# Two-layer transformer with differential, grouped-query and windowed attention and routed experts

A Trainium2 kernel in raw Bass, and a series of changes to it. Each change is traced through the code, then its result is given.

The kernel runs two layers over 256 context and 512 grid tokens held in `X` as six tiles of 128 rows, and writes the grid tokens out. Layer 0 uses a two-map attention phase `PA` and a grouped-query phase `PBB`; layer 1 uses the windowed phase `PN`; each layer ends with a projection, a router and 32 experts with overflow blocks. The five engines run separate programs that meet only at semaphores, and counts carry the iteration `i`, the unit `u` and a phase or layer offset. Within attention the tensor engine writes scores into banks of `PB`, the vector engine takes maxima, the scalar engine applies the exponential, and transposed probabilities pass through banks 4 and 5. Most SBUF scratch is a view of `BIG`, `HT` or `OO`, so reuse of bytes also rests on semaphore waits.

## The inputs

The reference program's inputs, by name, type and shape:

~~~text
x: float32 [1, 512, 1024]
c: float32 [1, 1024]
ctx: float32 [1, 256, 1024]
c_ctx: float32 [1024]
w_mod: float32 [2, 1024, 6144]
b_mod: float32 [2, 6144]
ln_g: float32 [2, 2, 1024]
ln_b: float32 [2, 2, 1024]
w_in_even: float32 [1, 1024, 2304]
w_out_even: float32 [1, 1024, 1024]
diff_lam: float32 [1, 4, 64]
diff_subln_g: float32 [1, 128]
gqa_qk_g: float32 [1, 2, 64]
w_in_odd: float32 [1, 1024, 3072]
w_out_odd: float32 [1, 1024, 1024]
na_rpb: float32 [1, 16, 15, 31]
router_g: float32 [2, 1024, 4]
router_e: float32 [2, 1024, 32]
w1: float32 [2, 32, 1024, 512]
w3: float32 [2, 32, 1024, 512]
w2: float32 [2, 32, 512, 1024]
~~~

## The kernel

This version passes the check below. Parts that the changes do not touch are left out, as marked.

~~~python
import math
from contextlib import ExitStack
import concourse.bass as bass
from concourse import mybir
P = 128
D = 1024
KT = D // P
SEQ, CTX = 512, 256
NTOK = CTX + SEQ
NT = NTOK // P
NCT = CTX // P
DEPTH = 2
MOE_TOK = [NTOK, SEQ]
GRID_W, ROWS_N, WIN_W = 64, SEQ // 64, 16
RPB_H, RPB_W = 15, 31
HD = 64
NE, NG, EPG = 32, 4, 8
DE = 512
EVEN_IN, ODD_IN = 2304, 3072
ALPHA = (2.0 * DEPTH) ** 0.25
LAM_INIT = 0.8 - 0.6 * math.exp(0.0)
EPS = 1e-6
BIG_NEG = -1.0e30
CAP = 96
MUL = (1 << 16) // CAP + 1
assert all((r * MUL) >> 16 == r // CAP for r in range(NTOK))
NOV = (2 * NTOK - 1) // CAP
NB = NE + NOV
EMPTY = 1 << 20
C_ID, C_TRI, C_ONE, C_IOTA, C_PRIO, C_PRIO4, C_TOK, C_MASK = 0, 128, 256, 384, 416, 448, 452, 458
C_W = 458 + 34
SLOT = 12288
# ... lines 33 to 38 left out
    def __init__(self, eng, sem):
        self.eng, self.sem, self.base, self.n = eng, sem, 0, 0
    def did(self, ins):
        ins.then_inc(self.sem, 1)
        self.n += 1
    def settle(self):
        self.eng.wait_ge(self.sem, self.base + self.n)
    def then(self, ins):
        self.did(ins)
        self.settle()
    def enter(self, i, per):
        self.outer, self.per = self.base + self.n, per
        self.base, self.n = self.outer + i * per, 0
    def leave(self, count):
        assert self.n == self.per, (self.n, self.per)
        self.base, self.n = self.outer + count * self.per, 0
def build(nc, A, out):
    f32, i32 = mybir.dt.float32, mybir.dt.int32
    ALU, ACT, AX = mybir.AluOpType, mybir.ActivationFunctionType, mybir.AxisListType
    ds = bass.ds
    ctx = ExitStack()
    def dram(name, shape, dt=f32):
        return nc.dram_tensor(name, shape, dt).ap()
# ... lines 62 to 65 left out
    RPB = RPB_H * RPB_W
    LR = 16 * RPB
    SKEW = LR + 7 * RPB_W + 15 + 32
    skew_d = dram("rpb_skewed", [P * SKEW + 64])
    with ctx:
        def sb(name, shape, dt=f32):
            return ctx.enter_context(nc.sbuf_tensor(name, shape, dt))
        sems = {}
        def S(name):
            if name not in sems:
                sems[name] = ctx.enter_context(nc.semaphore(name))
            return sems[name]
        X = sb("X", [P, NT, D])
        HT = sb("HT", [P, KT, NTOK])
        OO = sb("OO", [P, NT, D])
        ROWS = sb("ROWS", [P, 8, D])
        BIG = sb("BIG", [P, 2 * SLOT])
        CO = sb("CO", [P, C_W])
        TOKI = sb("TOKI", [P, 2, NT], i32)
        SC = sb("SC", [P, KT, 2])
        MT = sb("MT", [P, DEPTH, 2, 48])
        RW = sb("RW", [P, KT, NG + NE])
        LG = sb("LG", [P, NT, NG + NE])
        SUBG = sb("SUBG", [P, P])
        LAM = sb("LAM", [P, 4])
        NMX = sb("NMX", [P, 4, 4])
        SUM = sb("SUM", [P, 4, 4])
        RCP = sb("RCP", [P, 4, 4])
        MS = sb("MS", [P, 16])
        SUBMS = sb("SUBMS", [P, 2, 4])
        BN = sb("BN", [P, 2, 6])
        MV = sb("MV", [P, 4])
        MHALF = sb("MHALF", [P, 8])
        GATE = sb("GATE", [P, 2, NT])
        ADI = sb("ADI", [P, 2, NT], i32)
        RJ = sb("RJ", [P, NT + 1, NE], i32)
        IX = sb("IX", [P, 2], i32)
        IY = sb("IY", [P, 2], i32)
        OVI = sb("OVI", [1, DEPTH, 20], i32)
        IDX = sb("IDX", [P, NB], i32)
        IDT = sb("IDT", [P, NB], i32)
        PB = ctx.enter_context(nc.psum_tensor("PB", [P, 8, 512], f32))
        PF = PB[:, :, :].rearrange("p b n -> p (b n)")
        HF = HT[:, :, :].rearrange("p k n -> p (k n)")
        OF = OO[:, :, :].rearrange("p k n -> p (k n)")
# ... lines 111 to 118 left out
        WM = [BIG[:, 4096 * u:4096 * (u + 1)].rearrange("p (k n) -> p k n", k=KT) for u in range(3)]
        BM = [HF[0:2, :], ROWS[0:2, 0:6, :].rearrange("p a n -> p (a n)")]
        CROW = OF[0:2 * KT, 1056:1184]
        LMV = OF[:, 544:800].rearrange("p (a n) -> p a n", a=4)
        LMT = OF[:, 800:928].rearrange("p (a n) -> p a n", a=2)
        QG = OF[:, 928:1056].rearrange("p (a n) -> p a n", a=2)
        QT = BIG[:, Q0:Q0 + 1536].rearrange("p (s n) -> p s n", s=2)
        KTr, V = BIG[:, K0:K0 + 768], BIG[:, V0:V0 + 768].rearrange("p (t n) -> p t n", t=NT)
        BV = BIG[:, BV0:BV0 + 768].rearrange("p (t n) -> p t n", t=NT)
        BK = BIG[:, P0 + 1536:P0 + 3072].rearrange("p (s n) -> p s n", s=2)
        QQ = BIG[:, 0:3072].rearrange("p (i n) -> p i n", i=4)
        QC = BIG[:, RS0:RS0 + 768]
        WQ = BIG[:, WC0 + 3072:WC0 + 7168].rearrange("p (k n) -> p k n", k=KT)
        PR = BIG[:, P0:P0 + 3072].rearrange("p (u m n) -> p u m n", u=2, m=2)
        PT = BIG[:, PT0:PT0 + 1536].rearrange("p (u j n) -> p u j n", u=2, j=6)
        RS = BIG[:, RS0:RS0 + 512].rearrange("p (u n) -> p u n", u=2)
        RT = BIG[:, RT0:RT0 + 512].rearrange("p (u n) -> p u n", u=2)
        RO = BIG[:, RO0:RO0 + 512].rearrange("p (u n) -> p u n", u=2)
        RSW, RTW, ROW = (BIG[:, RS0 + 1024 * a:RS0 + 1024 * (a + 1)].rearrange("p (u n) -> p u n", u=2) for a in range(3))
        PR1 = BIG[:, P0:P0 + 1536].rearrange("p (u n) -> p u n", u=2)
        PR4 = BIG[:, P0:P0 + 2048].rearrange("p (u n) -> p u n", u=4)
        WC = [BIG[:, WC0 + 3072 * u:WC0 + 3072 * (u + 1)].rearrange("p (k n) -> p k n", k=KT) for u in range(2)]
        WO = [BIG[:, WO0 + 4096 * n:WO0 + 4096 * (n + 1)].rearrange("p (k n) -> p k n", k=KT) for n in range(2)]
        TAB = BIG[:, TA0:TA0 + 2304].rearrange("p (a t s n) -> p a t s n", a=3, t=NT, s=2)
        RAW = BIG[:, 9216:9216 + 2 * 256].rearrange("p (s n) -> p s n", s=2)
        GT = BIG[:, 9728:9728 + 2048].rearrange("p (s a n) -> p s a n", s=2, a=2)
        H2T = BIG[:, H2T0:H2T0 + 2048].rearrange("p (u k n) -> p u k n", u=2, k=KT)
        TMP = BIG[:, TMP0:TMP0 + 1024]
        SQ = BIG[:, TMP0 + 1024:TMP0 + 1536].rearrange("p (h n) -> p h n", h=4)
# ... lines 148 to 150 left out
        XG = [HF[:, 1024 * u:1024 * (u + 1)] for u in range(2)]
        XT = [HF[:, 2048 + 768 * u:2048 + 768 * (u + 1)].rearrange("p (k n) -> p k n", k=KT) for u in range(2)]
        SG = [HF[:, 3584 + 384 * u:3584 + 384 * (u + 1)].rearrange("p (k n) -> p k n", k=4) for u in range(2)]
        HX = [HF[:, 4352 + 384 * u:4352 + 384 * (u + 1)].rearrange("p (k n) -> p k n", k=4) for u in range(2)]
        YS = [OF[:, 1024 * u:1024 * (u + 1)] for u in range(2)]
        YG = [OF[:, 2048 * (u + 1):2048 * (u + 2)].rearrange("p (k n) -> p k n", k=2) for u in range(2)]
        def grid(n, w=NE):
            return OF[:, 2048 + 192 * n:2048 + 192 * n + NT * w].rearrange("p (t e) -> p t e", t=NT)
        ROW_G, ROW_SC, ROW_SH, ROW_LG, ROW_LB = 0, 2, 4, 6, 7
# ... lines 160 to 165 left out
        CREDIT = dict(y_a=1, y_d=1)
        def wait(eng, what, l, n):
            eng.wait_ge(S(what), n + l * LAYER0.get(what, 0) + CREDIT.get(what, 0))
        def lone_wait(eng, sem, n):
            eng.wait_ge(sem, n)
            eng.nop(nofuse=True)
# ... lines 172 to 179 left out
        def m_of(t):
            return 1 if t < NCT else 0
        def mod_row(l, part, m):
            return mod_d[l][48 * m + 8 * part:48 * m + 8 * part + 8, :].rearrange("j n -> (j n)").partition_broadcast(P)
        PIECES = [(NCT, slice(0, 64), 0), (NCT, slice(64, P), GRID_W - 8)] + [
            (NCT + j, slice(0, P), 16 * j - 8) for j in range(1, 4)]
        def cols(rows, col, part):
            n = (part.stop - part.start) // ROWS_N
            return rows.rearrange("(r c) d -> c r d", c=GRID_W)[col:col + n, :, :]
        def edge(a):
            return a.rearrange("p (a n) -> p a n", n=64)[:, 0:8:7, :]
        tiles_of = [list(range(NT)), list(range(NCT, NT))]
        MOE_TILES = tiles_of
        PER_MAP = ("scores", "max", "exp")
        UNIT_STEPS = PER_MAP + ("probs_T", "pt_a", "pt_d", "o", "o_out")
        class Phase:
            def __init__(self, name, iters, units, maps, local):
                self.name, self.iters, self.units, self.maps, self.local = name, iters, units, maps, local
                self.nu = len(units)
                self.ahead = 2 if local else 1
                self.rs, self.rt, self.ro = (RSW, RTW, ROW) if name in ("kv", "q0") else (RS, RT, RO)
                self.before = dict.fromkeys(UNIT_STEPS, 0)
            def s(self, what):
                return S(f"att_{what}" if what in UNIT_STEPS else f"{self.name}_{what}")
            def wait(self, eng, what, n):
                eng.wait_ge(self.s(what), n + (self.before[what] if what in UNIT_STEPS else 0))
            def after(self, other):
                for w in UNIT_STEPS:
                    self.before[w] = other.before[w] + other.iters * other.nu * (other.maps if w in PER_MAP else 1)
                return self
            def nk(self, t):
                return CTX if (t < NCT) else NTOK
            def jt(self, t):
                if self.local:
                    return ([2, 5, 0, 1] if t == NCT else [t - 1, t, 0, 1]), 4
                return ([0, 1], 1) if t < NCT else ([0, 1, 2, 3, 4, 5], 4)
            def region(self, u, m):
                if self.local:
                    return u % 4
                return 2 * m if self.maps == 2 else 2 * (u % 2)
        PA = Phase("a0", 4, [(t, 0) for t in range(NT)], 2, False)
        PBB = Phase("b0", 4, [(t, s) for s in range(2) for t in range(NT)], 1, False).after(PA)
        KV, QP = Phase("kv", 1, [], 1, False), Phase("q0", 1, [], 1, False)
        PN = Phase("n1", 8, [(t, s) for s in range(2) for t in range(NCT, NT)], 1, True).after(PBB)
        block = ctx.enter_context(nc.Block())
        @block.sync
        def _(sp):
            for l in range(DEPTH):
                wm = A["w_mod"][l].rearrange("(k p) n -> p k n", p=P)
                for i_ in ([None] if l else [0, None]):
                    if i_ == 0:
                        for u in range(3):
                            sp.dma_start(WM[u], wm[:, :, 512 * u:512 * (u + 1)]).then_inc(S(f"wmod_loaded{u}"), 16)
                        continue
                    lo = 0 if l else 1
                    with sp.Fori(lo, 4) as i:
                        for u in range(3):
                            sp.wait_ge(S("wmod_used"), 12 * l + i * 3 + (u - 2))
                            sp.dma_start(WM[u], wm[:, :, ds(i * 1536 + 512 * u, 512)]).then_inc(S(f"wmod_loaded{u}"), 16)
            def head_weights(ph, src, parts, cols):
                with sp.Fori(0, ph.iters // 2) as i2:
                    for b in range(2):
                        i = i2 * 2 + b
                        ph.wait(sp, "w_free", i + 1)
# ... lines 244 to 257 left out
                def load(e, u, up, down):
                    sp.dma_start(W1[u], w1[e]).then_inc(up, 16)
                    sp.dma_start(W3[u], w3[e]).then_inc(up, 16)
                    return down
# ... lines 262 to 277 left out
            wd = A["w_in_odd"][0].rearrange("(k p) n -> p k n", p=P)
            head_weights(PA, we, [(0, 128, 0, 128), (128, 128, 512, 128), (256, 128, 1024, 128)], 384)
            sp.wait_ge(S("a0_w_free"), 6)
            sp.dma_start(WC[0][:, :, 0:256], we[:, :, 2048:2304]).then_inc(S("kv_loaded"), 16)
# ... lines 282 to 289 left out
            for n, t in enumerate(tiles_of[1]):
                wait(sp, "x_new", 1, n + 1)
                for t_, half, col in PIECES:
                    if t_ == t:
                        sp.dma_start(cols(out[0], col, half), X[half, t, :]).then_inc(S("stored"), 16)
            sp.wait_ge(S("stored"), 16 * len(PIECES))
        @block.tensor
        def _(pe):
            mm = nc.tensor.matmul
            tr = nc.tensor.transpose
            pe.wait_ge(S("const_loaded"), 16)
            pe.wait_ge(S("c_loaded"), 32)
            tr(PB[:, 7, 0:2 * KT], CROW, ident[0:2 * KT, 0:2 * KT]).then_inc(S("c_T"), 1)
            pe.wait_ge(S("silu_c"), 1)
# ... lines 304 to 316 left out
            def stage_a(l):
                for n, t in enumerate(range(NT)):
                    if l == 0:
                        if t < NCT:
                            pe.wait_ge(S("ctx_loaded"), 16)
                        else:
                            pe.wait_ge(S("x_loaded"), 16 * len(PIECES))
                    else:
                        pe.wait_ge(S("x_new"), n + 1)
# ... lines 326 to 331 left out
            def project_rows(ph, i, w, width, trs):
                def mms(t):
                    if t >= 2:
                        ph.wait(pe, "pj_out", 6 * i + t - 1)
                    for k in range(KT):
                        last = mm(PB[:, 6 + t % 2, 0:width], HT[:, k, P * t:P * (t + 1)], w[:, k, 0:width],
                                  start=k == 0, stop=k == KT - 1)
                    last.then_inc(ph.s("pj"), 1)
                def trans(t):
                    ph.wait(pe, "rope", 6 * i + t + 1)
                    if t >= 2:
                        ph.wait(pe, "qk_out", 6 * i + t - 1)
                    for n in range(trs):
                        last = tr(PB[:, 4 + t % 2, P * n:P * (n + 1)], ph.ro[:, t % 2, P * n:P * (n + 1)], ident)
                    last.then_inc(ph.s("qk_T"), 1)
                for t in range(NT):
                    mms(t)
                    if t:
                        trans(t - 1)
                trans(NT - 1)
            def attention(ph, i, keys, v, q=None):
                def scores(u):
                    t, s = ph.units[u]
                    if ph.maps == 2 and u >= 1:
                        ph.wait(pe, "exp", (ph.nu * i + u) * 2)
                    if ph.local and u >= 4:
                        ph.wait(pe, "max", ph.nu * i + u - 3)
                    if ph.maps == 1 and not ph.local and u >= 2:
                        ph.wait(pe, "exp", ph.nu * i + u - 1)
                    for m in range(ph.maps):
                        r = ph.region(u, m)
                        qt = (q if q is not None else QT[:, m if ph.maps == 2 else s, :])[:, P * (t - (NCT if ph.local else 0)):][:, 0:P]
                        kt = keys if q is None else keys[:, s, :]
                        if ph.local:
                            a, b = (j - NCT for j in ph.jt(t)[0][0:2])
                            mm(PB[:, r, 0:P], qt, kt[:, CTX + P * a:CTX + P * (a + 1)], start=True, stop=True)
                            mm(PB[:, r, P:2 * P], qt, kt[:, CTX + P * b:CTX + P * (b + 1)], start=True, stop=True)
                            last = mm(PB[:, r, 256:512], qt, kt[:, 0:CTX], start=True, stop=True)
                        elif t < NCT:
                            last = mm(PB[:, r, 0:256], qt, kt[:, 0:CTX], start=True, stop=True)
                        else:
                            mm(PB[:, r, 0:512], qt, kt[:, 0:512], start=True, stop=True)
                            last = mm(PB[:, r + 1, 0:256], qt, kt[:, 512:NTOK], start=True, stop=True)
                        last.then_inc(ph.s("scores"), 1)
                def trans(u):
                    t, s = ph.units[u]
                    g = ph.nu * i + u
                    ph.wait(pe, "probs" if ph.maps == 2 else "exp", g + 1)
                    if ph.local and u >= 2:
                        ph.wait(pe, "pt_a", g - 1)
                    if not ph.local and u >= 1:
                        ph.wait(pe, "pt_a", g)
                        ph.wait(pe, "pt_d", g)
                    js, n0 = ph.jt(t)
                    src = PR[:, u % 2, 0, :] if ph.maps == 2 else PR4[:, u % 4, :] if ph.local else PR1[:, u % 2, :]
                    for j in range(len(js)):
                        b, c = (4 + (u % 2 if ph.local else 0), j) if j < n0 else (5, j - n0)
                        last = tr(PB[:, b, P * c:P * (c + 1)], src[:, P * j:P * (j + 1)], ident)
                    last.then_inc(ph.s("probs_T"), 1)
                def values(u):
                    t, s = ph.units[u]
                    g = ph.nu * i + u
                    ph.wait(pe, "pt_a", g + 1)
                    if not ph.local:
# ... lines 396 to 403 left out
                for u in range(ph.ahead):
                    scores(u)
                for u in range(ph.nu):
                    if u + ph.ahead < ph.nu:
                        scores(u + ph.ahead)
                    trans(u)
                    if u:
                        values(u - 1)
                values(ph.nu - 1)
                ph.wait(pe, "o_out", ph.nu * (i + 1))
            def w_free(ph):
                for _ in range(2):
                    pe.nop(nofuse=True).then_inc(ph.s("w_free"), 1)
            def loop(ph, body):
                with pe.Fori(0, ph.iters // 2) as i2:
                    for b in range(2):
                        body(i2 * 2 + b, i2, b)
# ... lines 421 to 451 left out
            def stage_c(l):
# ... lines 453 to 465 left out
                def o_t(n):
                    return bank45(OO[:, tl[n], :], (lambda: pe.wait_ge(S("o_normed"), n + 1)) if l == 0 else (lambda: None))
                def h_t(n):
                    return bank45(OO[:, tl[n], :], lambda: wait(pe, "h2", l, n + 1))
                def mix(n, done):
                    wait(pe, "cTa", l, done)
                    wait(pe, "cTd", l, done)
                    if n >= 2:
                        wait(pe, "mix_used", l, n - 1)
                    t = tl[n]
                    for h in range(2):
                        for k in range(KT):
                            last = mm(PB[:, 2 * (n % 2) + h, 0:512], HT[:, k, P * t:P * (t + 1)], WO[h][:, k, :],
                                      start=k == 0, stop=k == KT - 1)
                    last.then_inc(S("mix"), 1)
                def route(n, done):
                    wait(pe, "cTa", l, done)
                    wait(pe, "cTd", l, done)
                    if n >= 2:
                        wait(pe, "lg_out", l, n - 1)
                    for k in range(KT):
                        last = mm(PB[:, 6 + n % 2, 0:NG + NE], H2T[:, n % 2, k, :], RW[:, k, :], start=k == 0, stop=k == KT - 1)
                    last.then_inc(S("lg"), 1)
                o_done = {0: o_t(0)}
                wait(pe, "wo_loaded", l, 32)
                wait(pe, "rw_loaded", l, 32)
                h_done = {}
                for n in range(n_t + 2):
                    if n < n_t:
                        if n + 1 < n_t:
                            o_done[n + 1] = o_t(n + 1)
                        mix(n, o_done[n])
                    if 1 <= n <= n_t:
                        h_done[n - 1] = h_t(n - 1)
                    if n == n_t:
                        pe.nop(nofuse=True).then_inc(S("up_free"), 1)
                    if n >= 2:
                        route(n - 2, h_done[n - 2])
                wait(pe, "lg_out", l, n_t)
                pe.nop(nofuse=True).then_inc(S("down_free"), 1)
            def ranks(l):
                tl = MOE_TILES[l]
                wait(pe, "chosen", l, 1)
                n = NE * len(tl)
                both = grid(2)[:, 0:len(tl), :].rearrange("p t e -> p (t e)")
                mm(PB[:, 6, 0:n], tri, both, start=True, stop=True)
                last = mm(PB[:, 6, 256:256 + n], ones, both, start=True, stop=True)
                last.then_inc(S("ranks"), 1)
            def experts(l):
                def x_t(e, u):
# ... lines 516 to 541 left out
                def main_up(e, u):
                    up(e, u, "xTa", "xTd", lambda: wait(pe, f"up_loaded{u}", l, (e + 2 - u) * 16),
                       ("up1", "up_free"))
                def main_down(e, u):
                    down(e, u, "hx", lambda: wait(pe, f"down_loaded{u}", l, (e + 2 - u) * 8),
                         "y_a", "y_d", "down_free")
# ... lines 548 to 575 left out
            pe.wait_ge(S("mod_ready"), 2)
            w_free(PA)
            stage_a(0)
            loop(PA, rows_iter(PA, 384, 2, 3, KTr, V))
            pe.wait_ge(S("kv_loaded"), 16)
            project_rows(KV, 0, WC[0], 256, 1)
            pe.wait_ge(S("kv_qk_out"), 6)
            pe.wait_ge(S("wq_loaded"), 16 * 8)
            project_rows(QP, 0, WQ, 512, 4)
            pe.wait_ge(S("q0_qk_out"), NT)
            pe.nop(nofuse=True).then_inc(S("wo_free"), 1)
            with pe.Fori(0, PBB.iters) as i:
                pe.wait_ge(S("q_copied"), i + 1)
                attention(PBB, i, BK, BV, QC)
            for name in ("up_free", "down_free"):
                pe.nop(nofuse=True).then_inc(S(name), 1)
# ... lines 592 to 600 left out
            stage_c(1)
            ranks(1)
            experts(1)
        @block.scalar
        def _(act):
            fn = nc.scalar.activation
            act.nop(nofuse=True).then_inc(S("y_a"), CREDIT["y_a"])
            act.dma_start(CO[:, :], A["consts"]).then_inc(S("const_loaded"), 16)
            act.dma_start(CROW[0:KT, :], A["c"].rearrange("o (k p) -> (o k) p", p=P)).then_inc(S("c_loaded"), 16)
            act.dma_start(CROW[KT:2 * KT, :], A["c_ctx"].rearrange("(k p) -> k p", p=P)).then_inc(S("c_loaded"), 16)
            for l in range(DEPTH):
                act.dma_start(BM[l], A["b_mod"][l].partition_broadcast(2)).then_inc(S("bmod_loaded"), 16)
            act.dma_start(QG[:, :, :].rearrange("p a n -> p (a n)"), A["gqa_qk_g"][0].rearrange("a n -> (a n)").partition_broadcast(P)).then_inc(S("small_loaded"), 16)
            act.dma_start(SUBG[:, :], A["diff_subln_g"][0].partition_broadcast(P)).then_inc(S("small_loaded"), 16)
            act.dma_start(LMV[:, :, :].rearrange("p a n -> p (a n)"), A["diff_lam"][0].rearrange("a n -> (a n)").partition_broadcast(P)).then_inc(S("small_loaded"), 16)
            act.wait_ge(S("c_T"), 1)
            fn(SC[:, :, :], PB[:, 7, 0:2 * KT].rearrange("p (m k) -> p k m", m=2), ACT.Silu).then_inc(S("silu_c"), 1)
            act.dma_start(X[:, 0:NCT, :], A["ctx"][0].rearrange("(t p) d -> p t d", p=P)).then_inc(S("ctx_loaded"), 16)
            for t, half, col in PIECES:
                act.dma_start(X[half, t, :], cols(A["x"][0], col, half)).then_inc(S("x_loaded"), 16)
            act.dma_start(TAB[:, 0, :, :, :], A["rope"]).then_inc(S("rope_loaded"), 16)
            act.wait_ge(S("lam_dots"), 1)
            fn(LAM[:, 0:2], LAM[:, 0:2], ACT.Exp).then_inc(S("lam_exp"), 1)
            for l in range(DEPTH):
                act.wait_ge(S("mod_rows"), 2 * (l + 1))
                act.dma_start(mod_d[l].rearrange("(m j) p -> m (j p)", m=2), BM[l]).then_inc(S("mod_stored"), 16)
            act.wait_ge(S("mod_ready"), 2)
            act.wait_ge(S("mod_stored"), 32)
            def rows_c(l):
                for m in range(2):
                    act.dma_start(ROWS[:, ROW_G + m, :], mod_row(l, 2, m)).then_inc(S("rows"), 16)
                    act.dma_start(ROWS[:, ROW_SC + m, :], mod_row(l, 4, m)).then_inc(S("rows"), 16)
                    act.dma_start(ROWS[:, ROW_SH + m, :], mod_row(l, 3, m)).then_inc(S("rows"), 16)
# ... lines 634 to 642 left out
            def modulate(l, n):
                m = m_of(n)
                wait(act, "xT", l, n + 1)
                for k in range(KT):
                    src = PB[:, 2 * (n % 2) + k // 4, P * (k % 4):P * (k % 4 + 1)]
                    dst = HT[:, k, P * n:P * (n + 1)]
                    if l and n == NCT:
                        src, dst = src.rearrange("p (a n) -> p a n", a=2), edge(HT[:, k, CTX:NTOK])
                    elif l and n > NCT:
                        dst = HT[:, k, P * n - HD:P * (n + 1) - HD]
                    last = fn(dst, src, ACT.Identity,
                              bias=MT[:, l, m, k:k + 1], scale=MT[:, l, m, 8 + k:9 + k])
                last.then_inc(S("hTa"), 1)
            def stage_f(l):
                n_t = len(tiles_of[l])
                yt = y_d[l].rearrange("(t p k) d -> t p k d", p=P, k=2)
                def load(n):
                    if n < n_t:
                        act.dma_start(YG[n % 2], yt[n]).then_inc(S(f"yg{n % 2}"), 16)
                def scale(n):
                    wait(act, f"yg{n % 2}", l, 16 * (n // 2 + 1))
                    y0 = YG[n % 2][:, 0, :]
                    fn(y0, y0, ACT.Copy, scale=GATE[:, 0, n:n + 1]).then_inc(S("y_scaled"), 1)
# ... lines 666 to 669 left out
                for n, t in enumerate(tiles_of[l]):
# ... lines 671 to 675 left out
                    load(n + 2)
                    if l + 1 < DEPTH and n:
                        modulate(l + 1, n - 1)
                if l + 1 < DEPTH:
                    modulate(l + 1, n_t - 1)
            def project_rows(ph, i, wqk, vdst, kdst, qdst, b0):
                def take(t):
                    ph.wait(act, "pj", 6 * i + t + 1)
                    if t >= 2:
                        ph.wait(act, "rope", 6 * i + t - 1)
                    if vdst is not None:
                        fn(vdst[:, t, :], PB[:, 6 + t % 2, wqk:wqk + P], ACT.Copy)
                    fn(ph.rs[:, t % 2, 0:wqk], PB[:, 6 + t % 2, 0:wqk], ACT.Copy).then_inc(ph.s("pj_out"), 1)
                def give(t):
                    ph.wait(act, "qk_T", 6 * i + t + 1)
                    n = 0
                    if ph is QP:
                        last = fn(QQ[:, :, P * t:P * (t + 1)], PB[:, 4 + t % 2, :].rearrange("p (i n) -> p i n", i=4), ACT.Copy,
                                  scale=HD ** -0.5)
                    elif ph is KV:
                        for s in range(2):
                            h = slice(HD * s, HD * (s + 1))
                            last = fn(BK[h, s, P * t:P * (t + 1)], PB[h, 4 + t % 2, 0:P], ACT.Copy)
                    elif qdst is not None:
                        for s in range(2):
                            h = slice(HD * s, HD * (s + 1))
                            last = fn(qdst[h, s, P * t:P * (t + 1)], PB[h, 4 + t % 2, 0:P], ACT.Copy, scale=HD ** -0.5)
                        n = 1
                    if kdst is not None:
                        last = fn(kdst[:, P * t:P * (t + 1)], PB[:, 4 + t % 2, P * n:P * (n + 1)], ACT.Copy)
                    last.then_inc(ph.s("qk_out"), 1)
                for t in range(NT):
                    take(t)
                    if t:
                        give(t - 1)
                give(NT - 1)
            def attention(ph, i):
                def exps(u):
                    t, s = ph.units[u]
                    g = ph.nu * i + u
                    if u >= 2 and not ph.local:
                        ph.wait(act, "probs_T", g - 1)
                    if u >= 4:
                        ph.wait(act, "o_out", g - 3)
                    for m in range(ph.maps):
                        r = ph.region(u, m)
                        ph.wait(act, "max", ph.maps * g + m + 1)
                        nm = NMX[:, u % 4, m:m + 1]
                        if ph.local:
                            fn(PR4[:, u % 4, :], PR4[:, u % 4, :], ACT.Exp, bias=nm,
                               accum_out=SUM[:, u % 4, 0:1]).then_inc(ph.s("exp"), 1)
                        else:
                            n = ph.nk(t)
                            dst = PR[:, u % 2, m, 0:n] if ph.maps == 2 else PR1[:, u % 2, 0:n]
                            fn(dst, PF[:, 512 * r:512 * r + n], ACT.Exp, bias=nm,
                               accum_out=SUM[:, u % 4, m:m + 1]).then_inc(ph.s("exp"), 1)
                def take(u):
                    t, s = ph.units[u]
                    g = ph.nu * i + u
                    js, n0 = ph.jt(t)
                    ph.wait(act, "probs_T", g + 1)
                    if u >= 2:
                        ph.wait(act, "o", g - 1)
                    fn(PT[:, u % 2, 0:n0, :], PB[:, 4 + (u % 2 if ph.local else 0), 0:P * n0].rearrange("p (j n) -> p j n", j=n0), ACT.Copy
                       ).then_inc(ph.s("pt_a"), 1)
                exps(0)
                for u in range(ph.nu):
                    if u + 1 < ph.nu:
                        exps(u + 1)
                    take(u)
# ... lines 746 to 749 left out
                def o_t(n):
                    cnt[0] += 1
                    wait(act, "cT", l, cnt[0])
                    t = tl[n]
                    fn(HT[:, 0:4, P * t:P * (t + 1)], PB[:, 4, :].rearrange("p (k n) -> p k n", k=4), ACT.Copy).then_inc(S("cTa"), 1)
                def h_t(n):
                    cnt[0] += 1
                    wait(act, "cT", l, cnt[0])
                    if n >= 2:
                        wait(act, "lg", l, n - 1)
                    fn(H2T[:, n % 2, 0:4, :], PB[:, 4, :].rearrange("p (k n) -> p k n", k=4), ACT.Copy).then_inc(S("cTa"), 1)
# ... lines 761 to 777 left out
            def experts(l):
                def x_t(e, u, s_t, s_out):
                    wait(act, s_t, l, e + 1)
                    fn(XT[u][:, 0:4, 0:CAP], PB[:, 4, :].rearrange("p (k n) -> p k n", k=4)[:, :, 0:CAP], ACT.Copy).then_inc(S(s_out), 1)
                def gate(e, u, s_up, s_sg):
                    wait(act, s_up, l, e + 1)
                    fn(SG[u], PB[:, 2 * u, 0:4 * CAP].rearrange("p (f n) -> p f n", f=4), ACT.Silu).then_inc(S(s_sg), 1)
                def y_out(e, u, s_down, base, s_out):
                    wait(act, s_down, l, base + e + 1)
                    fn(YS[u][0:CAP, 0:512], PB[0:CAP, 6, 0:512], ACT.Copy).then_inc(S(s_out), 1)
                def main_y(e, u, first=False):
                    if not first:
                        wait(act, f"y_stored{u}", l, (e - u) * 8)
                    y_out(e, u, "down_free", 2, "y_a")
# ... lines 792 to 815 left out
                    y_out(q, 0, "over_free", 1 + l, "over_ya")
                    lone_wait(act, S("over_block"), q + 1)
                overflow(act, l, over_block)
            rows_c(0)
            for n in range(NT):
                modulate(0, n)
            def half(ph, body):
                with act.Fori(0, ph.iters) as i:
                    body(i)
            half(PA, lambda i: (project_rows(PA, i, 256, V, KTr, QT, 0), attention(PA, i)))
            project_rows(KV, 0, 128, BV, None, None, 0)
            project_rows(QP, 0, 512, None, None, None, 0)
            act.wait_ge(S("q0_qk_out"), NT)
            def pair(i):
                fn(QC.unsqueeze(1), QQ[:, ds(i, 1), :], ACT.Copy).then_inc(S("q_copied"), 1)
                attention(PBB, i)
            half(PBB, pair)
            stage_c(0)
            act.wait_ge(S("h2"), NT)
            rows_f(0)
            routing(0)
            experts(0)
            stage_f(0)
            act.wait_ge(S("x_new"), NT)
            rows_c(1)
            def odd(i):
# ... lines 842 to 856 left out
                attention(ph, i)
            half(PN, odd)
            stage_c(1)
            wait(act, "h2", 1, 4)
# ... lines 861 to 865 left out
        def _(po):
# ... lines 867 to 880 left out
            def root(what, n, lo, hi, src):
                po.wait_ge(S(f"{what}_ms"), n)
                tt(src[:, lo:hi], src[:, lo:hi], MHALF[:, 0:hi - lo], ALU.pow).then_inc(S(f"{what}_root"), 1)
            def roots(what, count):
                with po.Fori(0, count) as n:
                    root(what, n + 1, 0, 2, MS)
# ... lines 887 to 890 left out
            def layer(l):
# ... lines 892 to 902 left out
                wait(po, "tokens", l, 1)
                def gather(col, u, s_ix, n_ix, s_x):
                    nc.gpsimd.tensor_copy(IX[0:CAP, u:u + 1], IDT[0:CAP, ds(col, 1)]).then_inc(S(s_ix), 1)
                    lone_wait(po, S(s_ix), n_ix + l * LAYER0.get(s_ix, 0))
                    po.indirect_dma_start(XG[u][0:CAP, :], None, h2_d[l], bass.IndirectOffsetOnAxis(ap=IX[0:CAP, u:u + 1], axis=0),
                                          bounds_check=MOE_TOK[l] - 1, oob_is_err=False).then_inc(S(s_x), 16)
                def scatter(col, u, s_iy, n_iy, s_y):
                    nc.gpsimd.tensor_copy(IY[0:CAP, u:u + 1], IDX[0:CAP, ds(col, 1)]).then_inc(S(s_iy), 1)
                    lone_wait(po, S(s_iy), n_iy + l * LAYER0.get(s_iy, 0))
                    po.indirect_dma_start(y_d[l], bass.IndirectOffsetOnAxis(ap=IY[0:CAP, u:u + 1], axis=0), YS[u][0:CAP, :], None,
                                          bounds_check=2 * MOE_TOK[l] - 1, oob_is_err=False).then_inc(S(s_y), 16)
                def main_scatter(e, u):
                    wait(po, "y_a", l, e + 1)
                    wait(po, "y_d", l, e + 1)
                    scatter(e, u, "iy", e + 1, f"y_stored{u}")
# ... lines 918 to 948 left out
            with po.Fori(0, PN.iters) as i:
                po.wait_ge(S("n1_w_free"), i + 2)
                po.wait_ge(PN.s("max"), i * PN.nu + PN.before["max"])
                src = bass.AP(skew_d.tensor, 8 + 7 * RPB_W + 7, [[SKEW, P], [RPB, 16], [1, 249]])
                po.dma_start(RAW[:, :, 0:249], src[:, ds(i * 2, 2), :]).then_inc(S("raw"), 16)
                po.wait_ge(S("raw"), (i + 1) * 16)
                for s in range(2):
                    def run(first, n):
                        r = RAW[:, s, first:first + 1]
                        return bass.AP(r.tensor, r.offset, [list(r.ap[0]), [1, n], [RPB_W, 8]])
# ... lines 959 to 965 left out
        def _(ve):
# ... lines 967 to 970 left out
            ve.wait_ge(S("small_loaded"), 48)
            ve.wait_ge(S("const_loaded"), 16)
            st.did(v.tensor_copy(TOKI[:, 0, :], CO[:, C_TOK:C_TOK + NT]))
            st.did(v.tensor_scalar(TOKI[:, 1, :], CO[:, C_TOK:C_TOK + NT], 1.0, None, ALU.add))
# ... lines 975 to 979 left out
            st.did(v.tensor_scalar(SUBG[:, :], SUBG[:, :], 1.0 - LAM_INIT, None, ALU.mult))
            ve.wait_ge(S("rope_loaded"), 16)
            for a in range(2):
                g = QG[:, a, :]
# ... lines 984 to 1006 left out
            def clear_q():
                st.did(v.memset(QT[HD:P, 0, :], 0.0))
                st.then(v.memset(QT[0:HD, 1, :], 0.0))
            def rope(ph, i, t, tab, groups, norm):
                w = HD * groups
                if t:
                    ph.wait(ve, "rope", 6 * i + t)
                ph.wait(ve, "pj_out", 6 * i + t + 1)
                x = ph.rs[:, t % 2, 0:w].rearrange("p (g n) -> p g n", g=groups)
# ... lines 1016 to 1031 left out
                if norm:
                    st.then(v.tensor_tensor(r1, r1, r2, ALU.add))
                    ph.wait(ve, "root", 6 * i + t + 1)
                    v.tensor_tensor(dst, r1, MS[:, 0:groups].unsqueeze(2).to_broadcast([P, groups, HD]), ALU.mult).then_inc(ph.s("rope"), 1)
                else:
                    v.tensor_tensor(dst, r1, r2, ALU.add).then_inc(ph.s("rope"), 1)
            def attention(ph, i, col):
                def maxima(u):
                    t, s = ph.units[u]
                    g = ph.nu * i + u
                    if u >= 4:
                        ph.wait(ve, "max", ph.maps * (g - 3))
                    for m in range(ph.maps):
                        r = ph.region(u, m)
                        ph.wait(ve, "scores", ph.maps * g + m + 1)
                        if ph.local:
                            if u >= 4:
# ... lines 1049 to 1058 left out
                def weigh(u):
                    t, s = ph.units[u]
                    g = ph.nu * i + u
                    n = ph.nk(t)
                    ph.wait(ve, "exp", 2 * g + 2)
                    if u >= 4:
                        ph.wait(ve, "o_out", g - 3)
# ... lines 1066 to 1079 left out
                def outs(u):
                    t, s = ph.units[u]
                    g = ph.nu * i + u
                    if ph.maps == 1:
                        if u >= 4:
                            ph.wait(ve, "o_out", g - 3)
                        ph.wait(ve, "exp", g + 1)
                        st.then(v.reciprocal(RCP[:, u % 4, 0:1], SUM[:, u % 4, 0:1]))
                    ph.wait(ve, "o", g + 1)
# ... lines 1089 to 1125 left out
                def o_t(n):
                    take(HT[:, 4:8, P * tl[n]:P * (tl[n] + 1)], n, False)
# ... lines 1128 to 1146 left out
            def routing(l):
                T = len(MOE_TILES[l])
# ... lines 1149 to 1153 left out
                GE, GOH = grid(6, NG)[:, 0:T, :], grid(7, NG)[:, 0:T, :]
# ... lines 1155 to 1183 left out
                _, _, END, BLK, ZERO = (ov[:, a, :] for a in range(5))
                RC = OF[:, 4352:4352 + 224].rearrange("p (t e) -> p t e", e=NE)[:, 0:T + 1, :]
                RCJ = OF[:, 4608:4608 + 224].rearrange("p (t e) -> p t e", e=NE)[:, 0:T + 1, :]
                BEFORE = OF[:, 4864:4864 + 224].rearrange("p (t e) -> p t e", e=NE)[:, 0:T + 1, :]
# ... lines 1188 to 1198 left out
                RANK, J, NOVE = RC[:, 0:T, :], RCJ[:, 0:T, :], RCJ[:, T, :]
# ... lines 1200 to 1224 left out
            def experts(l):
                def x_t(e, u, s_t, s_out, n):
                    wait(ve, s_t, l, n)
                    v.tensor_copy(XT[u][:, 4:8, 0:CAP], PB[:, 5, :].rearrange("p (k n) -> p k n", k=4)[:, :, 0:CAP]).then_inc(S(s_out), 1)
                def gate(u, n, s_sg, s_up, n_up, s_hx):
                    wait(ve, s_sg, l, n)
                    wait(ve, s_up, l, n_up)
                    v.tensor_tensor(HX[u], SG[u], PB[:, 2 * u + 1, 0:4 * CAP].rearrange("p (f n) -> p f n", f=4), ALU.mult).then_inc(S(s_hx), 1)
                def y_out(u, s_down, n, s_out):
                    wait(ve, s_down, l, n)
                    v.tensor_copy(YS[u][0:CAP, 512:1024], PB[0:CAP, 7, 0:512]).then_inc(S(s_out), 1)
                def main_x(e, u):
                    x_t(e, u, "xgT", "xTd", e + 1)
                def main_g(e, u):
                    gate(u, e + 1, "sg", "up_free", e + 3, "hx")
                def main_y(e, u, first=False):
                    if not first:
                        wait(ve, f"y_stored{u}", l, (e - u) * 8)
                    y_out(u, "down_free", e + 3, "y_d")
# ... lines 1244 to 1287 left out
                def move(n):
                    wait(ve, "lnf_root", l, n + 1)
                    v.tensor_scalar(MV[:, 0:1], MV[:, 2:3], MV[:, 1:2], -1.0, ALU.mult, ALU.mult).then_inc(S("lnf_moved"), 1)
                def back(n, t):
                    wait(ve, "lnf_done", l, n + 1)
                    st.then(v.tensor_tensor(X[:, t, :], X[:, t, :], ROWS[:, ROW_LG, :], ALU.mult))
                    v.tensor_tensor(X[:, t, :], X[:, t, :], ROWS[:, ROW_LB, :], ALU.add).then_inc(S("x_new"), 1)
# ... lines 1295 to 1306 left out
            def a_body(i):
                for t in range(NT):
                    rope(PA, i, t, 0, 4, False)
                attention(PA, i, lambda i, s: i * P)
            def b_body(i):
                attention(PBB, i, lambda i, s: i * HD + 512 + 256 * s)
# ... lines 1313 to 1335 left out
            def n_body(i):
                ve.wait_ge(S("bias"), (i + 1) * 6)
                attention(PN, i, lambda i, s: i * P + HD * s)
# ... lines 1339 to 1343 left out
_INS = ["x", "c", "ctx", "c_ctx", "w_mod", "b_mod", "ln_g", "ln_b", "w_in_even", "w_out_even", "diff_lam", "diff_subln_g",
# ... lines 1345 to 1373 left out
def kernel(**inputs):
# ... lines 1375 to 1380 left out
    aps = {n: nc.dram_tensor(f"in_{n}", list(a.shape), mybir.dt.from_np(a.dtype), kind="ExternalInput").ap() for n, a in arrays.items()}
    out = nc.dram_tensor("out", [1, SEQ, D], mybir.dt.float32, kind="ExternalOutput").ap()
# ... lines 1383 to 1386 left out
~~~

## The check

Each version is built for the chip and then run in the instruction-level simulator with its race detector on. The run must end, and the outputs must be finite and agree with the reference within bounds. A version can fail by a data race (a PSUM bank conflict among them), a semaphore race, a deadlock, NaN or inf, wrong values, a read of memory that it has not written, or a refusal by the build. The simulator fills memory that was never written with NaN and refuses most reads of bytes that still belong to an earlier tile.

## Change 1, to the kernel above

~~~diff
--- before.py
+++ after.py
@@ -217,8 +217,9 @@
                 if self.local:
                     return u % 4
                 return 2 * m if self.maps == 2 else 2 * (u % 2)
-        PA = Phase("a0", 4, [(t, 0) for t in range(NT)], 2, False)
-        PBB = Phase("b0", 4, [(t, s) for s in range(2) for t in range(NT)], 1, False).after(PA)
+        MIXED = [2, 0, 3, 1, 4, 5]
+        PA = Phase("a0", 4, [(t, 0) for t in MIXED], 2, False)
+        PBB = Phase("b0", 4, [(t, s) for s in range(2) for t in MIXED], 1, False).after(PA)
         KV, QP = Phase("kv", 1, [], 1, False), Phase("q0", 1, [], 1, False)
         PN = Phase("n1", 8, [(t, s) for s in range(2) for t in range(NCT, NT)], 1, True).after(PBB)
         block = ctx.enter_context(nc.Block())
@@ -352,13 +353,13 @@
             def attention(ph, i, keys, v, q=None):
                 def scores(u):
                     t, s = ph.units[u]
-                    if ph.maps == 2 and u >= 1:
-                        ph.wait(pe, "exp", (ph.nu * i + u) * 2)
                     if ph.local and u >= 4:
                         ph.wait(pe, "max", ph.nu * i + u - 3)
                     if ph.maps == 1 and not ph.local and u >= 2:
                         ph.wait(pe, "exp", ph.nu * i + u - 1)
                     for m in range(ph.maps):
+                        if ph.maps == 2 and u >= 1:
+                            ph.wait(pe, "exp", (ph.nu * i + u - 1) * 2 + (m + 1))
                         r = ph.region(u, m)
                         qt = (q if q is not None else QT[:, m if ph.maps == 2 else s, :])[:, P * (t - (NCT if ph.local else 0)):][:, 0:P]
                         kt = keys if q is None else keys[:, s, :]
@@ -495,12 +496,12 @@
                         if n + 1 < n_t:
                             o_done[n + 1] = o_t(n + 1)
                         mix(n, o_done[n])
+                    if n >= 2:
+                        route(n - 2, h_done[n - 2])
                     if 1 <= n <= n_t:
                         h_done[n - 1] = h_t(n - 1)
                     if n == n_t:
                         pe.nop(nofuse=True).then_inc(S("up_free"), 1)
-                    if n >= 2:
-                        route(n - 2, h_done[n - 2])
                 wait(pe, "lg_out", l, n_t)
                 pe.nop(nofuse=True).then_inc(S("down_free"), 1)
             def ranks(l):
~~~

The change reorders the units of `PA` and `PBB` through `MIXED`, splits the `exp` wait in `scores` into one per map, and calls `route(n - 2)` before `h_t(n - 1)`. Two things are to be checked: whether each map's `PB` region has been read by its `exp` before `scores` rewrites it, and whether every count in `attention` holds when context tiles no longer come first.

In `PA`, `region` returns `2 * m`, so every unit puts map 0 within banks 0 and 1 and map 1 within banks 2 and 3. `exps` raises `exp` once per map, map 0 first, so unit u - 1's read of map m is number (nu·i + u - 1)·2 + m + 1, the count in the new wait. That read itself waits for `max` at `ph.maps * g + m + 1`, so the vector engine has finished as well. Unit 0 of a later iteration follows `ph.wait(pe, "o_out", ph.nu * (i + 1))`. Each region is rewritten only after both readers.

`MIXED` holds tiles 0 to 5 once each, so `nu` stays 6 and 12 and the sums in `after` are unchanged. Waits count `u` or `g`, and slots follow `u % 2` or `u % 4`; `t` sets columns and widths. A context tile's `([0, 1], 1)` still puts one block in bank 4 and one in bank 5.

`route` still runs once per tile, on an `h_done[n - 2]` set one trip earlier, so the `lg` counts hold. Its `lg_out` wait, for n - 3, concerns a tile routed two trips earlier.

Verdict: it passes the check.

Result: the version passed the check.

## Change 2, on top of change 1

~~~diff
--- before.py
+++ after.py
@@ -229,6 +229,8 @@
                 wm = A["w_mod"][l].rearrange("(k p) n -> p k n", p=P)
                 for i_ in ([None] if l else [0, None]):
                     if i_ == 0:
+                        sp.wait_ge(S("c_loaded"), 32)
+                        sp.wait_ge(S("const_loaded"), 16)
                         for u in range(3):
                             sp.dma_start(WM[u], wm[:, :, 512 * u:512 * (u + 1)]).then_inc(S(f"wmod_loaded{u}"), 16)
                         continue
@@ -358,8 +360,6 @@
                     if ph.maps == 1 and not ph.local and u >= 2:
                         ph.wait(pe, "exp", ph.nu * i + u - 1)
                     for m in range(ph.maps):
-                        if ph.maps == 2 and u >= 1:
-                            ph.wait(pe, "exp", (ph.nu * i + u - 1) * 2 + (m + 1))
                         r = ph.region(u, m)
                         qt = (q if q is not None else QT[:, m if ph.maps == 2 else s, :])[:, P * (t - (NCT if ph.local else 0)):][:, 0:P]
                         kt = keys if q is None else keys[:, s, :]
~~~

The change makes the sync engine wait for `c_loaded` and `const_loaded` before the first `WM` loads, and removes the per-map `exp` wait from `scores`. Two things are to be checked: whether the increments that the new waits need arrive without depending on those loads, and whether another wait orders the `exp` reads of a `PB` region before `scores(u + 1)` writes it in `PA`.

The scalar engine starts with a `nop`, then issues the `CO` load with 16 on `const_loaded` and two `CROW` loads with 16 each on `c_loaded`. No wait stands before these three, and they fill `CO` and part of `OO`, not `WM`. The sync engine's waits for 32 and 16 are therefore met without any `WM` load, and the first place holds.

In `PA`, `ahead` is 1, so the tensor engine runs `scores(0)`, then `scores(1)`, and only then `trans(0)` with its `probs` wait. `region` gives `2 * m` for every unit, so both units write map 0 into bank 0. The two waits left in `scores` ask for `ph.local` or `ph.maps == 1`, and `PA` has neither.

Unit 0 is tile 2, with 768 keys over banks 0 and 1. Its map 0 raises `scores` to 1, which releases `maxima(0)` on that region. The tensor engine goes on through map 1 and straight into `scores(1)`, tile 0, whose first matmul writes bank 0 while the vector engine may still be reading it.

Verdict: it fails with a data race.

Result: the version failed with a data race.

~~~text
PsumBankConflict: PSUM bank conflict (core 0): DVE READ(PB) and the earlier PE WRITE(PB) both use PSUM bank 0, partitions 0-31, and nothing orders them: the earlier instruction is PE instruction #402 and engine DVE is only synchronized with PE instructions through #399. Two engines may not access one 2048-byte PSUM bank within the same 32-partition quadrant at the same time, reads included and whether or not their bytes overlap (here partitions 0-127 on PE and 0-127 on DVE): the bank is one single-ported RAM per partition and the hardware does not arbitrate. On trn2 the NEFF runs to completion and NRT reports TRAINIUM_NC_ERROR_TYPE_PSUM_COLLISION (NRT_EXEC_COMPLETED_WITH_ERR, code 1004), a colliding read can return corrupted data and a colliding Activation or DVE write is mostly dropped; measured for every pairing of a PE write, an Activation read or write and a DVE read or write in one block, clean across quadrants and across banks. Order the two with a semaphore wait, or put them on different banks. (neuron-cc's scheduler fences such pairs, in a pass concourse does not run; Tile serializes the accesses to each PSUM bank.)
[cut]
~~~

## Change 3, to the kernel above

~~~diff
--- before.py
+++ after.py
@@ -352,8 +352,6 @@
             def attention(ph, i, keys, v, q=None):
                 def scores(u):
                     t, s = ph.units[u]
-                    if ph.maps == 2 and u >= 1:
-                        ph.wait(pe, "exp", (ph.nu * i + u) * 2)
                     if ph.local and u >= 4:
                         ph.wait(pe, "max", ph.nu * i + u - 3)
                     if ph.maps == 1 and not ph.local and u >= 2:
@@ -495,6 +493,8 @@
                         if n + 1 < n_t:
                             o_done[n + 1] = o_t(n + 1)
                         mix(n, o_done[n])
+                    if n >= 2:
+                        route(n - 2, h_done[n - 2])
                     if 1 <= n <= n_t:
                         h_done[n - 1] = h_t(n - 1)
                     if n == n_t:
~~~

The change removes the two-map `exp` wait from `scores` and inserts a call of `route(n - 2, h_done[n - 2])` before `h_t(n - 1)`, with the later call kept. Two things are to be checked: whether the `lg` increments match the counts that their waiters use, and whether `scores(u + 1)` in `PA` writes a `PB` region only after unit `u`'s `exp` has read it.

`route` adds one to `lg` through its last matmul, and it now runs twice per tile. `lg` is 2 after tile 0, while `h_t` on the scalar engine counts one per tile with `wait(act, "lg", l, n - 1)`. This is a fault, but the scalar engine reaches `stage_c(0)` only after `half(PA, ...)` and `half(PBB, pair)`, so `PA` is met first.

`PA` has `maps` 2 and `ahead` 1. The tensor engine issues `scores(0)`, then `scores(1)`, before `trans(0)` can wait for `probs`. `region` is `2 * m`, so tile 0 and tile 1 both put map 0 into `PB[:, 0, 0:256]`. The waits that remain in `scores` require `ph.local` or `ph.maps == 1`, and both are false here.

Tile 0's map 0 raises `scores` to 1, and `maxima(0)` starts on bank 0. Two matmuls later in program order, with only map 1 of tile 0 between, tile 1's map 0 writes the same bank. Neither the maximum nor the `exp` of tile 0 has to be over, so the reader and the writer can meet in bank 0.

Verdict: it fails with a data race.

Result: the version failed with a data race.

~~~text
PsumBankConflict: PSUM bank conflict (core 0): DVE READ(PB) and the earlier PE WRITE(PB) both use PSUM bank 0, partitions 0-31, and nothing orders them: the earlier instruction is PE instruction #400 and engine DVE is only synchronized with PE instructions through #398. Two engines may not access one 2048-byte PSUM bank within the same 32-partition quadrant at the same time, reads included and whether or not their bytes overlap (here partitions 0-127 on PE and 0-127 on DVE): the bank is one single-ported RAM per partition and the hardware does not arbitrate. On trn2 the NEFF runs to completion and NRT reports TRAINIUM_NC_ERROR_TYPE_PSUM_COLLISION (NRT_EXEC_COMPLETED_WITH_ERR, code 1004), a colliding read can return corrupted data and a colliding Activation or DVE write is mostly dropped; measured for every pairing of a PE write, an Activation read or write and a DVE read or write in one block, clean across quadrants and across banks. Order the two with a semaphore wait, or put them on different banks. (neuron-cc's scheduler fences such pairs, in a pass concourse does not run; Tile serializes the accesses to each PSUM bank.)
[cut]
~~~

## Change 4, on top of change 1

~~~diff
--- before.py
+++ after.py
@@ -353,13 +353,13 @@
             def attention(ph, i, keys, v, q=None):
                 def scores(u):
                     t, s = ph.units[u]
+                    if ph.maps == 2 and u >= 1:
+                        ph.wait(pe, "exp", (ph.nu * i + u) * 2)
                     if ph.local and u >= 4:
                         ph.wait(pe, "max", ph.nu * i + u - 3)
                     if ph.maps == 1 and not ph.local and u >= 2:
                         ph.wait(pe, "exp", ph.nu * i + u - 1)
                     for m in range(ph.maps):
-                        if ph.maps == 2 and u >= 1:
-                            ph.wait(pe, "exp", (ph.nu * i + u - 1) * 2 + (m + 1))
                         r = ph.region(u, m)
                         qt = (q if q is not None else QT[:, m if ph.maps == 2 else s, :])[:, P * (t - (NCT if ph.local else 0)):][:, 0:P]
                         kt = keys if q is None else keys[:, s, :]
@@ -496,12 +496,12 @@
                         if n + 1 < n_t:
                             o_done[n + 1] = o_t(n + 1)
                         mix(n, o_done[n])
-                    if n >= 2:
-                        route(n - 2, h_done[n - 2])
                     if 1 <= n <= n_t:
                         h_done[n - 1] = h_t(n - 1)
                     if n == n_t:
                         pe.nop(nofuse=True).then_inc(S("up_free"), 1)
+                    if n >= 2:
+                        route(n - 2, h_done[n - 2])
                 wait(pe, "lg_out", l, n_t)
                 pe.nop(nofuse=True).then_inc(S("down_free"), 1)
             def ranks(l):
~~~

The change restores the single `exp` wait at the head of `scores` and the call of `route` after `h_t`, and keeps the `MIXED` unit order. Two things are to be checked: whether the restored count covers both maps of unit `u - 1` before their `PB` regions are rewritten, and whether the buffer and semaphore hand-offs in `attention` hold for units in `MIXED` order.

Unit u of `PA` writes map 0 within banks 0 and 1 and map 1 within banks 2 and 3, because `region` is `2 * m`. `exps` raises `exp` twice per unit, so unit u - 1's map 1 is number (nu·i + u - 1)·2 + 2, equal to the restored `(ph.nu * i + u) * 2`. The scalar queue is first in, first out, and each `exp` follows its own `max`, so both maps and both readers are done. The `exp` of unit u - 1 needs `probs_T` only through unit u - 3 and `o_out` only through unit u - 5, whose `trans` and `values` were issued earlier, so the tensor engine does not wait on its own later work.

`MIXED` is a permutation of 0 to 5, so `nu` is 6 and 12 and `after` adds the same offsets. `exps(u)` refills `PR[:, u % 2]` after `probs_T` g - 1, and `take(u)` refills `PT[:, u % 2]` after `o` g - 1; each names unit u - 2. `trans(u)` reuses banks 4 and 5 after `pt_a` and `pt_d` reach g. None of these depends on `t`, and a context tile's two blocks use both banks.

Verdict: it passes the check.

Result: the version passed the check.
